# One decoder layer: RMSNorm, four token mixers, projections and gated feed-forward

A Trainium2 kernel in Tile, and a series of changes to it. Each change is traced through the code, then its result is given.

The kernel keeps activations feature-major in `xT` and holds the scaled input as a float32r pair in `u`, a rounded part and its remainder. `stage_through` streams 1024-column chunks of `wall` through `raw`, ScalarE copies out the rounded part `hi`, VectorE subtracts to get `lo`, and TensorE accumulates the products in PSUM banks from `acc()`. While the projection blocks run, `side` steps generators that emit the gated linear attention, forgetting attention, pooling and convolution work, whose results go into `y`. The output projection is added to the residual in `xT`, the mixer pools close, and `hT` then holds the gated feed-forward activations for the down projection. Tile orders the engines by tracked reads and writes, and by releasing a slot once every access of its tile is done.

## The inputs

The reference program's inputs, by name, type and shape:

~~~text
x: float32 [1, 256, 2048]
norm_mix_g: float32 [1, 2048]
w_in: float32 [1, 2048, 5140]
conv_w: float32 [1, 3, 1, 512]
pool_w: float32 [1, 4, 128, 128]
pool_scale: float32 [1, 512]
gla_w_decay: float32 [1, 16, 256]
gla_b_decay: float32 [1, 256]
gla_out_g: float32 [1, 128]
fox_q_g: float32 [1, 128]
fox_k_g: float32 [1, 128]
fox_b_f: float32 [1, 4]
w_out: float32 [1, 2048, 2048]
norm_ffn_g: float32 [1, 2048]
w_gate: float32 [1, 2048, 5632]
w_up: float32 [1, 2048, 5632]
w_down: float32 [1, 5632, 2048]
~~~

## The kernel

This version passes the check below.

~~~python
from contextlib import ExitStack
import numpy as np
import concourse.bass as bass
import concourse.tile as tile
from concourse import mybir
from concourse._compat import with_exitstack
F32 = mybir.dt.float32
BF16 = mybir.dt.bfloat16
F32R = mybir.dt.float32r
U8 = mybir.dt.uint8
AF = mybir.ActivationFunctionType
ALU = mybir.AluOpType
AX = mybir.AxisListType
P = 128
T = 256
D = 2048
KT = D // P
FF = 5632
FT = FF // P
EPS = 1e-6
LOOK = 3
AHEAD = 200
WARM = 10
LEVELS = (32, 16, 8, 4, 2, 1)
CB, CC, CH, PU = 0, 512, 1024, 1536
GQ, GK, GV, GG, GA = 2048, 2304, 2560, 3072, 3584
FQ, FK, FV, FGATE = 3600, 4112, 4624, 5136
P_G1, P_G2, P_CONV, P_PSC, P_BDEC, P_OUTG, P_FQG, P_FKG, P_BF = 0, 16, 32, 44, 48, 50, 51, 52, 53
NPAR = 54
C_ID, C_ONE, C_CAUS, C_RST, C_CNT, NCON = 0, 128, 384, 640, 896, 960
def shape_constants():
    c = np.zeros((P, NCON), np.float32)
    i = np.arange(P)
    s, t = i[:, None], i[None, :]
    c[:, C_ID:C_ID + P] = s == t
    c[:, C_ONE:C_ONE + T] = 1.0
    c[:, C_CAUS + P:C_CAUS + T] = np.where(t <= s, 0.0, -1e30)
    c[:, C_RST:C_RST + T] = (np.arange(T) % 64) != 0
    for g in range(4):
        n = 2 << g
        c[:, C_CNT + 16 * g:C_CNT + 16 * (g + 1)] = np.float32(1.0) / np.minimum(np.arange(16) + 1, n).astype(np.float32)
    m = [(s // (2 * h) == t // (2 * h)) & (s // h != t // h) for h in LEVELS]
    m.append((s < 64) & (t >= 64))
    return c, np.stack(m, axis=1).astype(np.float32)
@with_exitstack
def trunk_kernel(ctx: ExitStack, tc: tile.TileContext, a, out):
    nc = tc.nc
    V, S, PE = nc.vector, nc.scalar, nc.tensor
    keep = ctx.enter_context(tc.tile_pool(name="keep", bufs=1))
    wpool = ctx.enter_context(tc.tile_pool(name="wpool", bufs=4))
    ev = ctx.enter_context(tc.tile_pool(name="ev", bufs=2))
    psA = ctx.enter_context(tc.tile_pool(name="psA", bufs=6, space=bass.MemoryType.PSUM))
    psM = ctx.enter_context(tc.tile_pool(name="psM", bufs=2, space=bass.MemoryType.PSUM))
    def acc():
        return psA.tile([P, 512], F32, name="acc")
    def misc():
        return psM.tile([P, 512], F32, name="misc")
    xT = keep.tile([P, KT, T], F32, name="xT")
    u = keep.tile([P, KT, 2, T], F32R, name="u")
    rb = keep.tile([P, T], F32, name="rb")
    con = keep.tile([P, NCON], F32, name="con")
    par = keep.tile([P, NPAR], F32, name="par")
    rcol = keep.tile([P, 2], F32, name="rcol")
    mixer = ExitStack()
    mx = mixer.enter_context(tc.tile_pool(name="mx", bufs=1))
    k4 = mixer.enter_context(tc.tile_pool(name="k4", bufs=7))
    k2 = mixer.enter_context(tc.tile_pool(name="k2", bufs=2))
    y = mx.tile([P, KT, 2, T], F32R, name="y")
    msk = mx.tile([P, 7, P], U8, name="msk")
    wdec = mx.tile([16, T], F32, name="wdec")
    poolw = mx.tile([P, 4, P], F32, name="poolw")
    wsm = y[:, 0:4].rearrange("p a b t -> p (a b t)").rearrange("p (k c) -> p k c", k=KT)
    wsm_raw = k2.tile([P, KT, 20], F32, name="wsm_raw", tag="ar", bufs=2)
    ident = con[:, C_ID:C_ID + P]
    ones = con[:, C_ONE:C_ONE + P]
    staged = {}
    issued = [0]
    total = a["wall"].shape[0]
    def stage_through(n, ahead=AHEAD, parts=1):
        while issued[0] <= min(n, total - 1):
            i = issued[0]
            raw = wpool.tile([P, 1024], F32, name="raw", bufs=4)
            hi, lo = [wpool.tile([P, 1040], F32R, name=f"{v}{i % 4}", bufs=1)[:, :1024] for v in ("hi", "lo")]
            with tc.high_priority(offset=ahead):
                for q in range(parts):
                    c = slice(q * 1024 // parts, (q + 1) * 1024 // parts)
                    nc.sync.dma_start(out=raw[:, c], in_=a["wall"][i][:, c])
                    S.copy(out=hi[:, c], in_=raw[:, c])
                    V.tensor_tensor(out=lo[:, c], in0=raw[:, c], in1=hi[:, c].bitcast(F32), op=ALU.subtract)
            staged[i] = (hi, lo)
            issued[0] += 1
    tasks, others = [], []
    used = [0]
    def side(n, queue=tasks):
        while n > 0 and queue:
            try:
                next(queue[0])
                n -= 1
            except StopIteration:
                queue.pop(0)
    def next_chunk():
        i = used[0]
        used[0] += 1
        stage_through(i + LOOK)
        return staged.pop(i)
    def block_fm(rhs, order, steps=0, tail=False):
        b = [acc(), acc()]
        n = len(order)
        for c0 in range(0, n, 4):
            hi, lo = next_chunk()
            hi = hi.rearrange("p (k c) -> p k c", k=4)
            lo = lo.rearrange("p (k c) -> p k c", k=4)
            if not tail:
                turns = [(kk, m) for kk in range(4) for m in range(2)]
                def whole():
                    for kk, m in turns:
                        PE.matmul(b[m], lhsT=hi[:, kk, m * P:(m + 1) * P], rhs=rhs[:, order[c0 + kk]],
                                  start=c0 + kk == 0, stop=c0 + kk == n - 1)
                def rest():
                    for kk, m in turns:
                        PE.matmul(b[m][:, T:], lhsT=lo[:, kk, m * P:(m + 1) * P], rhs=rhs[:, order[c0 + kk], 0],
                                  start=False, stop=False, skip_group_check=True)
                for f in (rest, whole) if c0 + 4 == n else (whole, rest):
                    f()
            if tail:
                turns = [(kk, m) for kk in range(4) for m in range(2)]
                if c0 + 4 == n:
                    turns = [(kk, m) for m in range(2) for kk in range(4)]
                for kk, m in turns:
                    k = order[c0 + kk]
                    cs = slice(m * P, (m + 1) * P)
                    o = b[m][:, :T]
                    PE.matmul(o, lhsT=hi[:, kk, cs], rhs=rhs[:, k, 0], start=c0 + kk == 0, stop=False)
                    PE.matmul(o, lhsT=hi[:, kk, cs], rhs=rhs[:, k, 1], start=False, stop=False)
                    PE.matmul(o, lhsT=lo[:, kk, cs], rhs=rhs[:, k, 0], start=False, stop=c0 + kk == n - 1)
            side(steps)
            side(1, others)
        return b
    def block_lead():
        banks = [acc(), acc()]
        for c in range(KT // 2):
            hi, lo = [v.rearrange("p (k c) -> p k c", k=2) for v in next_chunk()]
            for kk in range(2):
                k = 2 * c + kk
                for part, h in ((hi, 0), (hi, 1), (lo, 0)):
                    for m in range(4):
                        PE.matmul(banks[m // 2][:, (m % 2) * T:(m % 2 + 1) * T], lhsT=part[:, kk, m * P:(m + 1) * P],
                                  rhs=u[:, k, h], start=k == 0 and m % 2 == 0 and part is hi and h == 0,
                                  stop=k == KT - 1 and part is lo, skip_group_check=True)
            if c > 2:
                side(1)
        return [b.rearrange("p (m t) -> p m t", m=2) for b in banks]
    def block_tm(steps=0):
        b = [acc(), acc()]
        for c0 in range(0, KT, 2):
            hi, lo = next_chunk()
            hi = hi.rearrange("p (k c) -> p k c", k=2)
            lo = lo.rearrange("p (k c) -> p k c", k=2)
            for kk in range(2):
                k = c0 + kk
                for t in range(2):
                    ts = slice(t * P, (t + 1) * P)
                    PE.matmul(b[t], lhsT=u[:, k, 0, ts], rhs=hi[:, kk], start=k == 0, stop=False)
                    PE.matmul(b[t], lhsT=u[:, k, 1, ts], rhs=hi[:, kk], start=False, stop=False)
                    PE.matmul(b[t], lhsT=u[:, k, 0, ts], rhs=lo[:, kk], start=False, stop=k == KT - 1)
            side(steps)
            side(1, others)
        return b
    def halves(bank):
        t1 = ev.tile([P, T], F32, name="t1")
        S.copy(out=t1, in_=bank[:, T:])
        t2 = ev.tile([P, T], F32, name="t2")
        V.tensor_tensor(out=t2, in0=bank[:, :T], in1=t1, op=ALU.add)
        return t2
    def split_into(dst, src):
        S.copy(out=dst[:, 0], in_=src)
        V.tensor_tensor(out=dst[:, 1], in0=src, in1=dst[:, 0].bitcast(F32), op=ALU.subtract)
    def split_scaled(dst, src, scale):
        S.activation(out=dst[:, 0], in_=src, func=AF.Copy, scale=scale)
        V.scalar_tensor_tensor(out=dst[:, 1], in0=src, scalar=scale, in1=dst[:, 0].bitcast(F32),
                               op0=ALU.mult, op1=ALU.subtract)
    def rsqrt_of(dst, src, pool, mul, n):
        w = pool.tile([P, 64 if pool is ev else 3 * n], F32, name=f"rs{n}")
        v, r, q = [w[:, i * n:(i + 1) * n] for i in range(3)]
        V.tensor_scalar(out=v, in0=src, scalar1=mul, scalar2=EPS, op0=ALU.mult, op1=ALU.add)
        S.activation(out=r, in_=v, func=AF.Sqrt)
        V.reciprocal(out=r, in_=r)
        V.tensor_tensor(out=q, in0=r, in1=r, op=ALU.mult)
        V.scalar_tensor_tensor(out=q, in0=q, scalar=-0.5, in1=v, op0=ALU.mult, op1=ALU.mult)
        V.scalar_tensor_tensor(out=dst, in0=q, scalar=1.5, in1=r, op0=ALU.add, op1=ALU.mult)
    def token_rstd(sq):
        ps = misc()
        for t in range(2):
            PE.matmul(ps[:, t:t + 1], lhsT=sq[:, t * P:(t + 1) * P], rhs=con[:, C_ONE:C_ONE + 1], start=True, stop=True)
        rsqrt_of(rcol, ps[:, 0:2], ev, 1.0 / D, 2)
        yield
        yield
        ps2 = misc()
        for t in range(2):
            dg = ev.tile([P, P], F32, name="dg", bufs=1)
            V.tensor_scalar(out=dg, in0=ident, scalar1=rcol[:, t:t + 1], scalar2=None, op0=ALU.mult)
            PE.matmul(ps2[:, t * P:(t + 1) * P], lhsT=ones, rhs=dg, start=True, stop=True)
        S.copy(out=rb, in_=ps2[:, :T])
        yield
    first = tc.high_priority(offset=1000)
    first.__enter__()
    idle = k2.tile([P, 512], BF16, name="idle", tag="ee", bufs=1)
    V.memset(idle, 0.0)
    S.copy(out=rcol, in_=idle[:, 0:2])
    warm = misc()
    for i in range(WARM):
        PE.matmul(warm, lhsT=idle[:, 0:P], rhs=idle, start=True, stop=True)
    def split_u(k):
        g = par[:, P_G1 + k:P_G1 + k + 1]
        S.activation(out=u[:, k, 0], in_=xT[:, k], func=AF.Copy, scale=g)
        V.scalar_tensor_tensor(out=u[:, k, 1], in0=xT[:, k], scalar=g, in1=u[:, k, 0].bitcast(F32),
                               op0=ALU.mult, op1=ALU.subtract)
    nc.scalar.dma_start(out=par, in_=a["par"])
    V.memset(wsm.bitcast(F32), 0.0)
    for j in range(KT // 2):
        for ks in (slice(0, 1), slice(1, 2)) if j == 0 else (slice(2 * j, 2 * j + 2),):
            nc.sync.dma_start(out=xT[:, ks], in_=a["xT"][:, ks])
            if ks.start == 0:
                stage_through(0, 0, 2)
            for k in range(ks.start, ks.stop):
                split_u(k)
        stage_through(j, 0, 2)
    nc.sync.dma_start(out=wsm_raw, in_=a["wsm"])
    stage_through(8, 0)
    nc.sync.dma_start(out=con, in_=a["con"])
    first.__exit__(None, None, None)
    nc.sync.dma_start(out=wdec, in_=a["wdec"])
    sq = mx.tile([P, T], F32, name="sq")
    bs = acc()
    def first_norm():
        for j in range(4):
            part = k4.tile([P, 4, T], F32, name="sqp", tag="k4")
            S.activation(out=part, in_=xT[:, 4 * j:4 * j + 4], func=AF.Square)
            if j == 0:
                total_sq = part
            else:
                V.tensor_tensor(out=total_sq, in0=total_sq, in1=part, op=ALU.add)
            yield
        half = total_sq[:, 0:2]
        V.tensor_tensor(out=half, in0=half, in1=total_sq[:, 2:4], op=ALU.add)
        V.tensor_tensor(out=sq, in0=half[:, 0], in1=half[:, 1], op=ALU.add)
    def split_small():
        for c, w, s0 in ((0, 16, 0), (32, 4, 16)):
            S.copy(out=wsm[:, :, c:c + w], in_=wsm_raw[:, :, s0:s0 + w])
            V.tensor_tensor(out=wsm[:, :, 64 + c:64 + c + w], in0=wsm_raw[:, :, s0:s0 + w],
                            in1=wsm[:, :, c:c + w].bitcast(F32), op=ALU.subtract)
    def log_sigmoid(m, e, part, shape):
        S.activation(out=e, in_=e, func=AF.Exp, scale=-1.0)
        yield
        z = k2.tile(shape, F32, name="lsz", tag="qe", bufs=2)[part]
        V.tensor_scalar(out=z, in0=e, scalar1=2.0, scalar2=None, op0=ALU.add)
        w = k2.tile(shape, F32, name="lsw", tag="ke", bufs=2)[part]
        V.reciprocal(out=w, in_=z)
        yield
        yield
        yield
        yield
        V.tensor_tensor(out=z, in0=e, in1=w, op=ALU.mult)
        V.tensor_tensor(out=w, in0=z, in1=z, op=ALU.mult)
        yield
        V.tensor_scalar(out=e, in0=w, scalar1=1.0 / 13, scalar2=None, op0=ALU.mult)
        for c in (11, 9, 7, 5, 3):
            V.scalar_tensor_tensor(out=e, in0=e, scalar=1.0 / c, in1=w, op0=ALU.add, op1=ALU.mult)
            yield
        V.scalar_tensor_tensor(out=e, in0=e, scalar=1.0, in1=z, op0=ALU.add, op1=ALU.mult)
        V.scalar_tensor_tensor(out=m, in0=e, scalar=-2.0, in1=m, op0=ALU.mult, op1=ALU.add)
        yield
    gqT = k2.tile([P, 2, T], F32, name="gqT", bufs=1)
    gkT = k2.tile([P, 2, T], F32, name="gkT", bufs=1)
    cum = k2.tile([P, 2, T], F32, name="cum", bufs=1)
    pt = [k2.tile([P, 4, P], F32, name=f"pt{i}", bufs=1) for i in range(3)]
    fmin = mx.tile([36, T], F32, name="fmin")
    fe = fcum = mx.tile([36, T], F32, name="fe")
    fhl = [mx.tile([36, T], F32R, name=f"fhl{i}") for i in range(2)]
    sel = mx.tile([36, 512], F32R, name="sel")
    fcol = mx.tile([P, 2, 4], F32, name="fcol")
    fsel = slice(32, 36)
    def gates():
        t1 = k2.tile([36, 512], F32, name="sm1", tag="qe", bufs=2)
        S.copy(out=t1, in_=bs[64:100])
        t2 = k2.tile([36, 512], F32, name="sm2", tag="ke", bufs=2)
        V.tensor_tensor(out=t2, in0=bs[0:36], in1=t1, op=ALU.add)
        z = k2.tile([36, T], F32, name="smz", tag="qe", bufs=2)
        V.tensor_tensor(out=z, in0=t2[:, :T], in1=t2[:, T:], op=ALU.add)
        V.tensor_tensor(out=z, in0=z, in1=rb[0:36], op=ALU.mult)
        yield
        fs = slice(32, 36)
        bf = par[fs, P_BF:P_BF + 1]
        V.tensor_scalar(out=fmin[fs], in0=z[fs], scalar1=bf, scalar2=0.0, op0=ALU.add, op1=ALU.min)
        S.activation(out=fe[fs], in_=z[fs], func=AF.Abs, bias=bf)
        ps = misc()
        for f in range(2):
            PE.matmul(ps[:, f * T:(f + 1) * T], lhsT=wdec[:, f * P:(f + 1) * P], rhs=z[0:16], start=True, stop=True)
        m = k2.tile([P, 2, T], F32, name="gm", tag="ar", bufs=2)
        e = k2.tile([P, 2, T], F32, name="ge", tag="ee", bufs=1)
        for f in range(2):
            bd = par[:, P_BDEC + f:P_BDEC + f + 1]
            pf = ps[:, f * T:(f + 1) * T]
            V.tensor_scalar(out=m[:, f], in0=pf, scalar1=bd, scalar2=0.0, op0=ALU.add, op1=ALU.min)
            S.activation(out=e[:, f], in_=pf, func=AF.Abs, bias=bd)
        yield
        yield from log_sigmoid(m, e, slice(0, P), [P, 2, T])
        for f in range(2):
            V.tensor_tensor_scan(out=cum[:, f], data0=con[:, C_RST:C_RST + T], data1=m[:, f], initial=0.0,
                                 op0=ALU.mult, op1=ALU.add)
        yield
    def forget():
        fs = slice(32, 36)
        yield from log_sigmoid(fmin[fs], fe[fs], fs, [36, T])
        V.tensor_tensor_scan(out=fcum[fs], data0=con[fs, C_ONE:C_ONE + T], data1=fmin[fs], initial=0.0,
                             op0=ALU.mult, op1=ALU.add)
        V.tensor_scalar(out=sel[fs].rearrange("p (h q) -> p h q", h=4),
                        in0=ident[fs, 32:36, None].broadcast_to([4, 4, P]), scalar1=-1.0, scalar2=None, op0=ALU.mult)
        V.tensor_copy(out=fhl[0][fs], in_=fcum[fs])
        V.tensor_tensor(out=fhl[1][fs], in0=fcum[fs], in1=fhl[0][fs].bitcast(F32), op=ALU.subtract)
        yield
        yield
        ps = misc()
        for t in range(2):
            PE.transpose(out=ps[:, t * 4:t * 4 + 4], in_=fcum[fs, t * P:(t + 1) * P], identity=ident[fs, 32:36])
        V.tensor_copy(out=fcol.rearrange("p t h -> p (t h)"), in_=ps[:, 0:8])
        yield
    def scores(qe, ke, pairs):
        banks = [misc(), misc()]
        for n, (st, tt) in enumerate(pairs):
            for h in range(4):
                b = slice(64 * (h % 2), 64 * (h % 2) + 64)
                c = 2 * n + h // 2
                PE.matmul(banks[h % 2][:, c * P:(c + 1) * P], lhsT=ke[b, h // 2, st * P:(st + 1) * P],
                          rhs=qe[b, h // 2, tt * P:(tt + 1) * P], start=True, stop=True)
        return [x[:, :2 * len(pairs) * P].rearrange("p (c t) -> p c t", t=P) for x in banks]
    def gla():
        V.tensor_copy(out=msk, in_=msk_raw)
        a64 = None
        args = [(gqT, gkT)]
        for li in range(9):
            if li < 8:
                ar = k2.tile([P, 2, T], F32, name="ar", bufs=2)
                if li < 6:
                    h = LEVELS[li]
                    cv = cum.rearrange("p f (n two h) -> p (f n) two h", two=2, h=h)
                    av = ar.rearrange("p f (n two h) -> p (f n) two h", two=2, h=h)
                    ref = cv[:, :, 0, h - 1:h].broadcast_to([P, T // h, h])
                    V.tensor_tensor(out=av[:, :, 0], in0=ref, in1=cv[:, :, 0], op=ALU.subtract)
                    V.tensor_tensor(out=av[:, :, 1], in0=cv[:, :, 1], in1=ref, op=ALU.subtract)
                else:
                    cv = cum.rearrange("p f (c t) -> p f c t", c=4)
                    av = ar.rearrange("p f (c t) -> p f c t", c=4)
                    def last(c):
                        return cv[:, :, c, 63:64].broadcast_to([P, 2, 64])
                    if li == 6:
                        for c in (0, 2):
                            V.tensor_tensor(out=av[:, :, c], in0=last(c), in1=cv[:, :, c], op=ALU.subtract)
                            V.tensor_copy(out=av[:, :, c + 1], in_=cv[:, :, c + 1])
                        a64 = av
                    else:
                        V.tensor_tensor(out=av[:, :, 0], in0=a64[:, :, 0], in1=last(1), op=ALU.add)
                        V.tensor_tensor(out=av[:, :, 1], in0=last(1), in1=cv[:, :, 1], op=ALU.subtract)
                        V.tensor_copy(out=av[:, :, 2], in_=cv[:, :, 2])
                        V.tensor_tensor(out=av[:, :, 3], in0=cv[:, :, 3], in1=last(2), op=ALU.add)
                yield
                ee = k2.tile([P, 2, T], F32, name="ee", bufs=1)
                S.activation(out=ee, in_=ar, func=AF.Exp, scale=1.0 / 16)
                qe = k2.tile([P, 2, T], F32, name="qe", bufs=2)
                V.tensor_tensor(out=qe, in0=gqT, in1=ee, op=ALU.mult)
                yield
                ke = k2.tile([P, 2, T], F32, name="ke", bufs=2)
                V.tensor_tensor(out=ke, in0=gkT, in1=ee, op=ALU.mult)
                args.append((qe, ke))
                yield
            if li == 1:
                yield
                yield
            qa, ka = args.pop(0)
            if li < 8:
                for ps, dst in zip(scores(qa, ka, ((0, 0), (1, 1))), pt):
                    if li == 0:
                        V.tensor_tensor(out=dst, in0=ps, in1=ident[:, None, :].broadcast_to([P, 4, P]), op=ALU.mult)
                    else:
                        V.copy_predicated(out=dst, mask=msk[:, li - 1][:, None, :].broadcast_to([P, 4, P]), data=ps)
                    yield
            else:
                for ps, e in zip(scores(qa, ka, ((0, 1),)), range(2)):
                    S.copy(out=pt[2][:, 2 * e:2 * e + 2], in_=ps)
                yield
    def head_rstd(dst, src, n):
        s2 = k2.tile([P, n, P], F32, name="hsq", tag="ar", bufs=2)
        S.activation(out=s2, in_=src, func=AF.Square)
        V.tensor_reduce(out=dst, in_=s2, axis=AX.X, op=ALU.add)
    def gla_out(gv, sgg):
        ob = k4.tile([P, 2, 4, P], F32, name="ob", tag="k4")
        ss = mx.tile([P, 8], F32, name="gss")
        for t in range(2):
            ps = misc()
            for h in range(4):
                o = ps[:, h * P:(h + 1) * P]
                vs = slice(h * P, (h + 1) * P)
                if t == 0:
                    PE.matmul(o, lhsT=pt[h % 2][:, h // 2], rhs=gv[:, 0, vs], start=True, stop=True)
                else:
                    PE.matmul(o, lhsT=pt[2][:, 2 * (h % 2) + h // 2], rhs=gv[:, 0, vs], start=True, stop=False)
                    PE.matmul(o, lhsT=pt[h % 2][:, 2 + h // 2], rhs=gv[:, 1, vs], start=False, stop=True)
            S.copy(out=ob[:, t], in_=ps.rearrange("p (h v) -> p h v", h=4))
            head_rstd(ss[:, 4 * t:4 * t + 4], ob[:, t], 4)
            yield
        rs = mx.tile([P, 8], F32, name="grs")
        rsqrt_of(rs, ss, mx, 1.0 / P, 8)
        for _ in range(8):
            yield
        obv = ob.rearrange("p t h v -> p (t h) v")
        V.tensor_tensor(out=sgg, in0=sgg, in1=obv, op=ALU.mult)
        yield
        V.tensor_tensor(out=obv, in0=sgg, in1=rs[:, :, None].broadcast_to([P, 8, P]), op=ALU.mult)
        yield
        yield
        yield
        yield
        yield
        og = par[:, P_OUTG:P_OUTG + 1]
        for h in range(4):
            ps = misc()
            for t in range(2):
                PE.transpose(out=ps[:, t * P:(t + 1) * P], in_=ob[:, t, h], identity=ident)
            split_scaled(y[:, 8 + h], ps[:, :T], og)
            yield
    def fox_qk(qk, qkT):
        ss = mx.tile([P, 16], F32, name="fss")
        for i in range(4):
            head_rstd(ss[:, 4 * i:4 * i + 4], qk[i // 2][:, i % 2].rearrange("p (h d) -> p h d", h=4), 4)
            yield
        rs = mx.tile([P, 16], F32, name="frs")
        rsqrt_of(rs, ss, mx, 1.0 / P, 16)
        for _ in range(3):
            yield
        for i in range(2):
            qn = k4.tile([P, 8, P], F32, name="qn", tag="k4")
            V.tensor_tensor(out=qn, in0=qk[i].rearrange("p t (h d) -> p (t h) d", h=4),
                            in1=rs[:, 8 * i:8 * i + 8, None].broadcast_to([P, 8, P]), op=ALU.mult)
            yield
            yield
            yield
            qT = k4.tile([P, 4, T], F32, name="qT", tag="k4")
            g = par[:, P_FQG + i:P_FQG + i + 1]
            for h in range(4):
                ps = misc()
                for t in range(2):
                    PE.transpose(out=ps[:, t * P:(t + 1) * P], in_=qn[:, t * 4 + h], identity=ident)
                if i == 0:
                    V.tensor_scalar(out=qT[:, h], in0=ps[:, :T], scalar1=g, scalar2=float(P) ** -0.5,
                                    op0=ALU.mult, op1=ALU.mult)
                else:
                    S.activation(out=qT[:, h], in_=ps[:, :T], func=AF.Copy, scale=g)
                yield
            qkT.append(qT)
    def fox(qkT, fv):
        qT, kT = qkT
        mxv = mx.tile([P, 2, 4], F32, name="mxv")
        sm = mx.tile([P, 2, 4], F32, name="sm")
        fs = slice(32, 36)
        fb = k4.tile([P, 4, T], F32, name="fb", tag="k4")
        for e in range(2):
            ps = misc()
            for h in (2 * e, 2 * e + 1):
                for i in range(2):
                    PE.matmul(ps[:, (h % 2) * T:(h % 2 + 1) * T], lhsT=sel[fs, h * P:(h + 1) * P], rhs=fhl[i][fs],
                              start=i == 0, stop=i == 1)
            S.copy(out=fb[:, 2 * e:2 * e + 2], in_=ps.rearrange("p (h s) -> p h s", h=2))
            yield
        pr = []
        caus = con[:, None, C_CAUS + P:C_CAUS + T].broadcast_to([P, 4, P])
        for t in range(2):
            n = (t + 1) * P
            if t:
                lg = k4.tile([P, 4, n], F32, name="lg1", tag="k4")
            else:
                lg = k2.tile([P, 4, n], F32, name="lg0", tag="ke", bufs=2)
            V.tensor_tensor(out=lg[:, :, t * P:], in0=fb[:, :, t * P:n], in1=caus, op=ALU.add)
            if t:
                V.tensor_copy(out=lg[:, :, :P], in_=fb[:, :, :P])
            yield
            for h in range(4):
                ps = misc()
                PE.matmul(ps[:, :n], lhsT=qT[:, h, t * P:(t + 1) * P], rhs=kT[:, h, :n], start=True, stop=True)
                V.scalar_tensor_tensor(out=lg[:, h], in0=ps[:, :n], scalar=fcol[:, t, h:h + 1], in1=lg[:, h],
                                       op0=ALU.add, op1=ALU.add)
                yield
            V.tensor_reduce(out=mxv[:, t], in_=lg, axis=AX.X, op=ALU.max)
            yield
            yield
            V.tensor_tensor(out=lg, in0=lg, in1=mxv[:, t, :, None].broadcast_to([P, 4, n]), op=ALU.subtract)
            S.activation(out=lg, in_=lg, func=AF.Exp)
            yield
            yield
            V.tensor_reduce(out=sm[:, t], in_=lg, axis=AX.X, op=ALU.add)
            V.reciprocal(out=sm[:, t], in_=sm[:, t])
            yield
            yield
            V.tensor_tensor(out=lg, in0=lg, in1=sm[:, t, :, None].broadcast_to([P, 4, n]), op=ALU.mult)
            pr.append(lg)
            yield
            yield
        yield
        pT0 = k4.tile([P, 4, T], F32, name="pT0", tag="k4")
        pT1 = k2.tile([P, 4, P], F32, name="pT1", tag="qe", bufs=2)
        for h in range(5):
            if h < 4:
                ps = misc()
                PE.transpose(out=ps[:, 0:P], in_=pr[0][:, h], identity=ident)
                PE.transpose(out=ps[:, P:2 * P], in_=pr[1][:, h, 0:P], identity=ident)
                PE.transpose(out=ps[:, 2 * P:3 * P], in_=pr[1][:, h, P:], identity=ident)
                S.copy(out=pT0[:, h], in_=ps[:, :T])
                S.copy(out=pT1[:, h], in_=ps[:, T:T + P])
                yield
            if h:
                ps = misc()
                hs = slice((h - 1) * P, h * P)
                PE.matmul(ps[:, 0:T], lhsT=fv[:, 0, hs], rhs=pT0[:, h - 1], start=True, stop=False)
                PE.matmul(ps[:, P:T], lhsT=fv[:, 1, hs], rhs=pT1[:, h - 1], start=False, stop=True)
                split_into(y[:, 11 + h], ps[:, :T])
                yield
    def pool(pp):
        ps2 = [mx.tile([P, 16 + T], F32, name=f"psum{e}") for e in range(2)]
        for e in range(2):
            V.memset(ps2[e][:, 0:16], 0.0)
        for i in range(4):
            src = pp[:, i]
            for e in range(i + 1):
                s = ps2[e % 2]
                d = 1 << e
                V.tensor_tensor(out=s[:, 16:], in0=src[:, 16:], in1=src[:, 16 - d:16 + T - d], op=ALU.add)
                src = s
                if e % 2:
                    yield
            df = k2.tile([P, T], F32, name="df", tag="ar", bufs=2)
            V.scalar_tensor_tensor(out=df[:, 16:], in0=s[:, 32:], scalar=1.0 / (2 * d), in1=pp[:, i, 32:],
                                   op0=ALU.mult, op1=ALU.subtract)
            V.tensor_tensor(out=df[:, :16], in0=s[:, 16:32], in1=con[:, C_CNT + 16 * i:C_CNT + 16 * i + 16],
                            op=ALU.mult)
            V.tensor_tensor(out=df[:, :16], in0=df[:, :16], in1=pp[:, i, 16:32], op=ALU.subtract)
            yield
            yield
            ps = misc()
            PE.matmul(ps[:, :T], lhsT=poolw[:, i], rhs=df, start=True, stop=True)
            split_scaled(y[:, 4 + i], ps[:, :T], par[:, P_PSC + i:P_PSC + i + 1])
            yield
    every = list(range(KT))
    def twice(row):
        return row[:, None, :].broadcast_to([P, 2, T])
    def fm(dst, steps):
        b = block_fm(u, every, steps)
        for m in range(2):
            V.tensor_tensor(out=dst[m], in0=halves(b[m]), in1=rb, op=ALU.mult)
    def tm(name, steps, func=AF.Copy):
        d = k4.tile([P, 2, 512], F32, name=name, tag="k4")
        b = block_tm(steps)
        for t in range(2):
            S.activation(out=d[:, t], in_=b[t], func=func, scale=rcol[:, t:t + 1])
        return d
    tasks.append(first_norm())
    lead = block_lead()
    def finish_gq():
        split_small()
        yield from token_rstd(sq)
        V.scalar_tensor_tensor(out=gqT, in0=lead[0], scalar=0.125, in1=twice(rb), op0=ALU.mult, op1=ALU.mult)
        V.tensor_tensor(out=gkT, in0=lead[1], in1=twice(rb), op=ALU.mult)
        yield
    def small():
        for k in range(KT):
            PE.matmul(bs, lhsT=wsm[:, k], rhs=u[:, k], start=k == 0, stop=k == KT - 1)
        yield
    tasks.append(finish_gq())
    tasks.append(small())
    tasks.append(gates())
    msk_raw = k4.tile([P, 7, P], F32, name="msk_raw", tag="k4")
    nc.sync.dma_start(out=msk_raw, in_=a["msk"])
    tasks.append(gla())
    gv = tm("gv", 2)
    sgg = tm("sgg", 2, AF.Silu)
    tasks.append(gla_out(gv, sgg.rearrange("p t (h v) -> p (t h) v", h=4)))
    tasks.append(forget())
    fq = tm("fq", 3)
    fk = tm("fk", 3)
    qkT = []
    tasks.append(fox_qk((fq, fk), qkT))
    fv = tm("fv", 3)
    nc.sync.dma_start(out=poolw, in_=a["poolw"])
    tasks.append(fox(qkT, fv))
    pp = k4.tile([P, 4, 16 + T], F32, name="pp", tag="k4")
    V.memset(pp[:, :, 0:16], 0.0)
    for j in range(2):
        fm([pp[:, 2 * j + m, 16:] for m in range(2)], 2)
    others.append(pool(pp))
    cu = k4.tile([P, 4, 2 + T], F32, name="cu", tag="k4")
    V.memset(cu[:, :, 0:2], 0.0)
    for j in range(2):
        fm([cu[:, 2 * j + m, 2:] for m in range(2)], 2)
    for j in range(2):
        hb = k2.tile([P, 2, T], F32, name="hb", tag="ar", bufs=2)
        hb = [hb[:, m] for m in range(2)]
        fm(hb, 2)
        for m in range(2):
            V.tensor_tensor(out=cu[:, 2 * j + m, 2:], in0=cu[:, 2 * j + m, 2:], in1=hb[m], op=ALU.mult)
    cy = k4.tile([P, 4, T], F32, name="cy", tag="k4")
    def conv():
        for i in range(4):
            def wj(j):
                return par[:, P_CONV + 4 * j + i:P_CONV + 4 * j + i + 1]
            V.tensor_scalar(out=cy[:, i], in0=cu[:, i, 2:], scalar1=wj(2), scalar2=None, op0=ALU.mult)
            for j in range(2):
                V.scalar_tensor_tensor(out=cy[:, i], in0=cu[:, i, j:j + T], scalar=wj(j), in1=cy[:, i],
                                       op0=ALU.mult, op1=ALU.add)
                yield
    others.append(conv())
    for j in range(2):
        hb = k2.tile([P, 2, T], F32, name="hb", tag="ar", bufs=2)
        hb = [hb[:, m] for m in range(2)]
        fm(hb, 4)
        for m in range(2):
            i = 2 * j + m
            V.tensor_tensor(out=cy[:, i], in0=cy[:, i], in1=hb[m], op=ALU.mult)
            split_into(y[:, i], cy[:, i])
    side(10 ** 6)
    side(10 ** 6, others)
    order = list(range(8, 16)) + list(range(4, 8)) + list(range(4))
    for j in range(KT // 2):
        b = block_fm(y, order)
        for m in range(2):
            i = 2 * j + m
            t2 = halves(b[m])
            V.tensor_tensor(out=xT[:, i], in0=t2, in1=xT[:, i], op=ALU.add)
            split_scaled(u[:, i], xT[:, i], par[:, P_G2 + i:P_G2 + i + 1])
            s1 = k2.tile([P, T], F32, name="s1", tag="ar", bufs=2) if i else sq
            nc.gpsimd.tensor_tensor(out=s1, in0=xT[:, i], in1=xT[:, i], op=ALU.mult)
            if i:
                nc.gpsimd.tensor_tensor(out=sq, in0=sq, in1=s1, op=ALU.add)
    mixer.close()
    ffn = ctx.enter_context(tc.tile_pool(name="ffn", bufs=1))
    hT = ffn.tile([P, FT, 2, T], F32R, name="hT")
    def finish_h(j, b):
        gt = halves(b[0])
        V.tensor_tensor(out=gt, in0=gt, in1=rb, op=ALU.mult)
        S.activation(out=gt, in_=gt, func=AF.Silu)
        up = halves(b[1])
        V.tensor_tensor(out=up, in0=up, in1=rb, op=ALU.mult)
        V.tensor_tensor(out=up, in0=up, in1=gt, op=ALU.mult)
        split_into(hT[:, j], up)
        yield
    for j in range(FT):
        if j == 0:
            early = block_fm(u, every)
            tasks += [token_rstd(sq), finish_h(0, early)]
        else:
            tasks.append(finish_h(j, block_fm(u, every, 2)))
            if j > 1:
                side(10)
    side(10)
    for j in range(KT // 2):
        tail = j == KT // 2 - 1
        b = block_fm(hT, list(range(FT)), tail=tail)
        for m in range(2):
            i = 2 * j + m
            t2 = ev.tile([P, T], F32, name="t2") if tail else halves(b[m])
            V.tensor_tensor(out=t2, in0=b[m][:, :T] if tail else t2, in1=xT[:, i], op=ALU.add)
            nc.sync.dma_start(out=out[i * P:(i + 1) * P], in_=t2)
def pack_columns(w, groups, per):
    rows = w.shape[0]
    parts = []
    for cols in groups:
        v = np.concatenate([w[:, lo:hi] for lo, hi in cols], axis=1)
        v = v.reshape(rows // (per * P), per, P, v.shape[1]).transpose(0, 2, 1, 3)
        parts.append(v.reshape(v.shape[0], P, -1))
    return parts
def lay_out(inputs):
    f = {k: np.asarray(v) for k, v in inputs.items()}
    w_in, w_out, w_down = f["w_in"][0], f["w_out"][0], f["w_down"][0]
    w_gu = np.concatenate([f["w_gate"][0], f["w_up"][0]], axis=1)
    a = {}
    a["xT"] = f["x"][0].T.reshape(KT, P, T).transpose(1, 0, 2)
    par = np.zeros((P, NPAR), np.float32)
    par[:, P_G1:P_G1 + KT] = f["norm_mix_g"][0].reshape(KT, P).T
    par[:, P_G2:P_G2 + KT] = f["norm_ffn_g"][0].reshape(KT, P).T
    par[:, P_CONV:P_CONV + 12] = f["conv_w"][0].reshape(12, P).T
    par[:, P_PSC:P_PSC + 4] = f["pool_scale"][0].reshape(4, P).T
    par[:, P_BDEC:P_BDEC + 2] = f["gla_b_decay"][0].reshape(2, P).T
    par[:, P_OUTG] = f["gla_out_g"][0]
    par[:, P_FQG] = f["fox_q_g"][0]
    par[:, P_FKG] = f["fox_k_g"][0]
    par[32:36, P_BF] = f["fox_b_f"][0]
    a["par"] = par
    a["con"], a["msk"] = shape_constants()
    a["wdec"] = f["gla_w_decay"][0]
    a["poolw"] = f["pool_w"][0].transpose(1, 0, 2)
    small = np.concatenate([w_in[:, GA:GA + 16], w_in[:, FGATE:FGATE + 4]], axis=1)
    a["wsm"] = small.reshape(KT, P, 20).transpose(1, 0, 2)
    def wide(c0, n=1):
        return [[(c0 + 256 * i, c0 + 256 * (i + 1))] for i in range(n)]
    parts = pack_columns(w_in, [[(c, c + 512)] for c in (GQ, GV, GG, FQ, FK, FV)], 2)
    parts += pack_columns(w_in, wide(PU, 2) + wide(CC, 2) + wide(CH, 2) + wide(CB, 2), 4)
    rows = np.concatenate([w_out[1024:], w_out[512:1024], w_out[:512]], axis=0)
    parts += pack_columns(rows, wide(0, 8), 4)
    parts += pack_columns(w_gu, [[(j * P, (j + 1) * P), (FF + j * P, FF + (j + 1) * P)] for j in range(FT)], 4)
    parts += pack_columns(w_down, wide(0, 8), 4)
    a["wall"] = np.concatenate(parts, axis=0)
    return {k: np.ascontiguousarray(v) for k, v in a.items()}
def kernel(**inputs):
    import concourse.bacc as bacc
    from concourse.bass_utils import run_bass_kernel_spmd
    arrays = lay_out(inputs)
    nc = bacc.Bacc("TRN2", target_bir_lowering=False, num_devices=1)
    a = {k: nc.dram_tensor("in_" + k, v.shape, mybir.dt.from_np(v.dtype), kind="ExternalInput").ap()
         for k, v in arrays.items()}
    out = nc.dram_tensor("out_T", (D, T), F32, kind="ExternalOutput").ap()
    with tile.TileContext(nc) as tc:
        trunk_kernel(tc, a, out)
    r = run_bass_kernel_spmd(nc, [{"in_" + k: v for k, v in arrays.items()}], core_ids=[0])
    return np.ascontiguousarray(r.results[0]["out_T"].T)[None]
~~~

## The check

Each version is built for the chip and then run in the instruction-level simulator with its race detector on. The run must end, and the outputs must be finite and agree with the reference within bounds. A version can fail by a data race (a PSUM bank conflict among them), a semaphore race, a deadlock, NaN or inf, wrong values, a read of memory that it has not written, or a refusal by the build. The simulator fills memory that was never written with NaN and refuses most reads of bytes that still belong to an earlier tile. Tile gives a tile its slot at its first write; tiles of one tag take their slots in the order in which the code first writes them, while other ready work may be reordered; a deadlock over slots is found when the kernel is built.

## Change 1, to the kernel above

~~~diff
--- before.py
+++ after.py
@@ -137,19 +137,24 @@
             side(1, others)
         return b
     def block_lead():
-        banks = [acc(), acc()]
-        for c in range(KT // 2):
-            hi, lo = [v.rearrange("p (k c) -> p k c", k=2) for v in next_chunk()]
-            for kk in range(2):
-                k = 2 * c + kk
-                for part, h in ((hi, 0), (hi, 1), (lo, 0)):
-                    for m in range(4):
-                        PE.matmul(banks[m // 2][:, (m % 2) * T:(m % 2 + 1) * T], lhsT=part[:, kk, m * P:(m + 1) * P],
-                                  rhs=u[:, k, h], start=k == 0 and m % 2 == 0 and part is hi and h == 0,
-                                  stop=k == KT - 1 and part is lo, skip_group_check=True)
-            if c > 2:
-                side(1)
-        return [b.rearrange("p (m t) -> p m t", m=2) for b in banks]
+        b = [acc(), acc()]
+        for k0 in range(0, KT, 2):
+            if k0 % 4 == 0:
+                hi, lo = [v.rearrange("p (k c) -> p k c", k=4) for v in next_chunk()]
+            def whole():
+                for k in (k0, k0 + 1):
+                    for m in range(2):
+                        PE.matmul(b[m], lhsT=hi[:, k % 4, m * P:(m + 1) * P], rhs=u[:, k], start=k == 0,
+                                  stop=k == KT - 1)
+            def rest():
+                for k in (k0, k0 + 1):
+                    for m in range(2):
+                        PE.matmul(b[m][:, T:], lhsT=lo[:, k % 4, m * P:(m + 1) * P], rhs=u[:, k, 0], start=False,
+                                  stop=False, skip_group_check=True)
+            end = k0 + 2 == KT
+            for f in (rest, whole) if end else (whole, rest):
+                f()
+        return b
     def block_tm(steps=0):
         b = [acc(), acc()]
         for c0 in range(0, KT, 2):
@@ -180,14 +185,16 @@
         V.scalar_tensor_tensor(out=dst[:, 1], in0=src, scalar=scale, in1=dst[:, 0].bitcast(F32),
                                op0=ALU.mult, op1=ALU.subtract)
     def rsqrt_of(dst, src, pool, mul, n):
-        w = pool.tile([P, 64 if pool is ev else 3 * n], F32, name=f"rs{n}")
-        v, r, q = [w[:, i * n:(i + 1) * n] for i in range(3)]
+        v = pool.tile([P, n], F32, name=f"rs_v{n}")
         V.tensor_scalar(out=v, in0=src, scalar1=mul, scalar2=EPS, op0=ALU.mult, op1=ALU.add)
+        r = pool.tile([P, n], F32, name=f"rs_r{n}")
         S.activation(out=r, in_=v, func=AF.Sqrt)
         V.reciprocal(out=r, in_=r)
+        q = pool.tile([P, n], F32, name=f"rs_q{n}")
         V.tensor_tensor(out=q, in0=r, in1=r, op=ALU.mult)
-        V.scalar_tensor_tensor(out=q, in0=q, scalar=-0.5, in1=v, op0=ALU.mult, op1=ALU.mult)
-        V.scalar_tensor_tensor(out=dst, in0=q, scalar=1.5, in1=r, op0=ALU.add, op1=ALU.mult)
+        V.tensor_tensor(out=q, in0=q, in1=v, op=ALU.mult)
+        V.tensor_scalar(out=q, in0=q, scalar1=-0.5, scalar2=1.5, op0=ALU.mult, op1=ALU.add)
+        V.tensor_tensor(out=dst, in0=r, in1=q, op=ALU.mult)
     def token_rstd(sq):
         ps = misc()
         for t in range(2):
@@ -410,8 +417,7 @@
             yield
         rs = mx.tile([P, 8], F32, name="grs")
         rsqrt_of(rs, ss, mx, 1.0 / P, 8)
-        for _ in range(8):
-            yield
+        yield
         obv = ob.rearrange("p t h v -> p (t h) v")
         V.tensor_tensor(out=sgg, in0=sgg, in1=obv, op=ALU.mult)
         yield
@@ -435,8 +441,7 @@
             yield
         rs = mx.tile([P, 16], F32, name="frs")
         rsqrt_of(rs, ss, mx, 1.0 / P, 16)
-        for _ in range(3):
-            yield
+        yield
         for i in range(2):
             qn = k4.tile([P, 8, P], F32, name="qn", tag="k4")
             V.tensor_tensor(out=qn, in0=qk[i].rearrange("p t (h d) -> p (t h) d", h=4),
~~~

The change rewrites block_lead to take 256-column chunks with the correction products in a bank half of their own, spells out rsqrt_of with separate tiles, and shortens two runs of yields. Two things are to be checked: whether the chunks block_lead takes from wall have the layout and count its slices assume, and whether the banks it returns have the shape and sums finish_gq reads as gqT and gkT.

`lay_out` packs the first part of `wall` with `[[(c, c + 512)] for c in (GQ, GV, GG, FQ, FK, FV)], 2`. A chunk therefore holds two 128-row tiles of 512 columns, and q with k fills chunks 0 to 7. The new `block_lead` calls `next_chunk()` only at `k0` = 0, 4, 8 and 12 and views each chunk with `k=4`. In chunk 0, slice 1 is then columns 256 to 511 of row tile 0, the k weights, yet it is multiplied by `u[:, 1]`. Weights and activations disagree from k = 1 on. Four chunks are also left over, so the `gv` block starts at chunk 4, inside q and k, and every later block is displaced by four.

`whole` puts `hi` times both halves of `u[:, k]` into columns 0:256 and 256:512, and `rest` adds the `lo` product to 256:512. `return b` hands back flat banks with the halves unsummed. `finish_gq` scales `lead[0]` into `gqT`, so `gqT[:, 1]` receives correction terms instead of q columns 128 to 255, and `gkT` takes `b[1]`, summed from columns 128 to 255 of each slice. This second fault meets sums already wrong.

Verdict: it gives wrong values.

Result: the version gave wrong values.

~~~text
output 0 (1, 256, 2048): relative error 1.429e+00 (under 2e-2 is asked for); farthest at (0, 210, 1941): -402.8832092285156 for 475.5914001464844
~~~

## Change 2, to the kernel above

~~~diff
--- before.py
+++ after.py
@@ -217,19 +217,21 @@
                                op0=ALU.mult, op1=ALU.subtract)
     nc.scalar.dma_start(out=par, in_=a["par"])
     V.memset(wsm.bitcast(F32), 0.0)
-    for j in range(KT // 2):
-        for ks in (slice(0, 1), slice(1, 2)) if j == 0 else (slice(2 * j, 2 * j + 2),):
+    for j in range(4):
+        for h in (0, 2):
+            ks = slice(4 * j + h, 4 * j + h + 2)
             nc.sync.dma_start(out=xT[:, ks], in_=a["xT"][:, ks])
-            if ks.start == 0:
-                stage_through(0, 0, 2)
-            for k in range(ks.start, ks.stop):
-                split_u(k)
-        stage_through(j, 0, 2)
+            if h == 0:
+                stage_through(j, 0, 2)
+            split_u(4 * j + h)
+            split_u(4 * j + h + 1)
     nc.sync.dma_start(out=wsm_raw, in_=a["wsm"])
-    stage_through(8, 0)
+    first.__exit__(None, None, None)
     nc.sync.dma_start(out=con, in_=a["con"])
-    first.__exit__(None, None, None)
     nc.sync.dma_start(out=wdec, in_=a["wdec"])
+    msk_raw = k4.tile([P, 7, P], F32, name="msk_raw", tag="k4")
+    nc.sync.dma_start(out=msk_raw, in_=a["msk"])
+    nc.sync.dma_start(out=poolw, in_=a["poolw"])
     sq = mx.tile([P, T], F32, name="sq")
     bs = acc()
     def first_norm():
@@ -274,8 +276,9 @@
     gkT = k2.tile([P, 2, T], F32, name="gkT", bufs=1)
     cum = k2.tile([P, 2, T], F32, name="cum", bufs=1)
     pt = [k2.tile([P, 4, P], F32, name=f"pt{i}", bufs=1) for i in range(3)]
+    fcum = mx.tile([36, T], F32, name="fcum")
     fmin = mx.tile([36, T], F32, name="fmin")
-    fe = fcum = mx.tile([36, T], F32, name="fe")
+    fe = mx.tile([36, T], F32, name="fe")
     fhl = [mx.tile([36, T], F32R, name=f"fhl{i}") for i in range(2)]
     sel = mx.tile([36, 512], F32R, name="sel")
     fcol = mx.tile([P, 2, 4], F32, name="fcol")
~~~

The change regroups the opening loads of xT and weight chunks, ends the first priority block sooner, adds earlier loads of msk_raw and poolw, and gives fcum its own tile. Two things are to be checked: whether the msk_raw that gla reads is a loaded tile still owning its k4 slot, and whether all pools open together, with fcum added to mx, fit in an SBUF partition.

The early `msk_raw` takes a `k4` slot and is filled by its DMA. The lines before `tasks.append(gla())` still run `msk_raw = k4.tile([P, 7, P], F32, name="msk_raw", tag="k4")` and load it again. `gla` is a generator, so `V.tensor_copy(out=msk, in_=msk_raw)` runs only when `side` steps it and reads the second binding, a loaded tile that keeps its slot until that copy. The first tile has no reader and is released after its DMA. This place holds.

Per partition, `keep` takes 53 KiB, `wpool` 16 + 8 × 4160 bytes = 48.5 KiB, `ev` 5 KiB and `k4` 7 × 4352 bytes = 29.75 KiB. `mx` held 45.5625 KiB with `fe` and `fcum` as one tile; `fcum = mx.tile([36, T], F32, name="fcum")` reserves 1 KiB more on every partition, giving 46.5625. These sum to 182.8125 KiB.

`k2` is opened last. Its six single tiles take 12 KiB, `ar`, `qe` and `ke` 4 KiB each and `ee` 2 KiB, which is 26. The total is 208.8125 KiB. The Trainium skill (SBUF — State Buffer) leaves about 208 KiB usable, so `k2` has no room.

Verdict: the build refuses it.

Result: the version was refused by the build.

~~~text
ValueError: Not enough space for pool "k2" with 26 kb per partition, max_allocated=0 in MemoryType.SB. There was 25.03125 kb per partition left
  Pool allocated at kernel.py:67
  line 722, in kernel: trunk_kernel(tc, a, out)
~~~

## Change 3, to the kernel above

~~~diff
--- before.py
+++ after.py
@@ -197,7 +197,7 @@
         yield
         ps2 = misc()
         for t in range(2):
-            dg = ev.tile([P, P], F32, name="dg", bufs=1)
+            dg = ev.tile([P, P], F32, name="dg")
             V.tensor_scalar(out=dg, in0=ident, scalar1=rcol[:, t:t + 1], scalar2=None, op0=ALU.mult)
             PE.matmul(ps2[:, t * P:(t + 1) * P], lhsT=ones, rhs=dg, start=True, stop=True)
         S.copy(out=rb, in_=ps2[:, :T])
~~~

The change drops bufs=1 from the dg tile in token_rstd, so dg takes the ev pool's default of two buffers. Two things are to be checked: whether each dg slot is rewritten only after the matmul into ps2 that reads it, and whether the ev pool with the second dg buffer fits in SBUF beside keep, wpool and the mixer pools.

In `token_rstd` each pass of `for t in range(2):` writes one `dg` by `V.tensor_scalar` and reads it by `PE.matmul(ps2[:, t * P:(t + 1) * P], lhsT=ones, rhs=dg, start=True, stop=True)`. With two buffers the passes t = 0 and t = 1 use separate slots. The generator runs twice, so the third `dg` takes the first slot again, and Tile lets it be written only after the matmul that read the earlier tile. This place holds.

Per partition, `ev` now holds `t1` and `t2` twice at 1 KiB (4 KiB), `rs2` twice at 256 bytes and `dg` twice at 512 bytes: 5.5 KiB. Beside it stand `keep` with 53 KiB, `wpool` with 48.5, `mx` with 45.5625 and `k4` with 7 × 4352 bytes = 29.75. That is 182.3125 KiB.

`k2`, the last mixer pool, needs 12 KiB for its single tiles, 12 for `ar`, `qe` and `ke`, and 2 for `ee`, so 26. The total is 208.3125 KiB, above the 208 that the Trainium skill (SBUF — State Buffer) gives as usable; `k2` cannot be placed.

Verdict: the build refuses it.

Result: the version was refused by the build.

~~~text
ValueError: Not enough space for pool "k2" with 26 kb per partition, max_allocated=0 in MemoryType.SB. There was 25.53125 kb per partition left
  Pool allocated at kernel.py:67
  line 719, in kernel: trunk_kernel(tc, a, out)
~~~

## Change 4, to the kernel above

~~~diff
--- before.py
+++ after.py
@@ -80,7 +80,8 @@
         while issued[0] <= min(n, total - 1):
             i = issued[0]
             raw = wpool.tile([P, 1024], F32, name="raw", bufs=4)
-            hi, lo = [wpool.tile([P, 1040], F32R, name=f"{v}{i % 4}", bufs=1)[:, :1024] for v in ("hi", "lo")]
+            hi = wpool.tile([P, 1024], F32R, name="hi")
+            lo = wpool.tile([P, 1024], F32R, name="lo")
             with tc.high_priority(offset=ahead):
                 for q in range(parts):
                     c = slice(q * 1024 // parts, (q + 1) * 1024 // parts)
@@ -110,18 +111,20 @@
             hi, lo = next_chunk()
             hi = hi.rearrange("p (k c) -> p k c", k=4)
             lo = lo.rearrange("p (k c) -> p k c", k=4)
-            if not tail:
-                turns = [(kk, m) for kk in range(4) for m in range(2)]
-                def whole():
-                    for kk, m in turns:
-                        PE.matmul(b[m], lhsT=hi[:, kk, m * P:(m + 1) * P], rhs=rhs[:, order[c0 + kk]],
-                                  start=c0 + kk == 0, stop=c0 + kk == n - 1)
-                def rest():
-                    for kk, m in turns:
-                        PE.matmul(b[m][:, T:], lhsT=lo[:, kk, m * P:(m + 1) * P], rhs=rhs[:, order[c0 + kk], 0],
-                                  start=False, stop=False, skip_group_check=True)
-                for f in (rest, whole) if c0 + 4 == n else (whole, rest):
-                    f()
+            for kk in range(4):
+                k = order[c0 + kk]
+                first, last = c0 + kk == 0, c0 + kk == n - 1
+                if tail:
+                    continue
+                for m in range(2):
+                    cs = slice(m * P, (m + 1) * P)
+                    def whole():
+                        PE.matmul(b[m], lhsT=hi[:, kk, cs], rhs=rhs[:, k], start=first, stop=last)
+                    def rest():
+                        PE.matmul(b[m][:, T:], lhsT=lo[:, kk, cs], rhs=rhs[:, k, 0], start=False, stop=False,
+                                  skip_group_check=True)
+                    for f in (whole, rest) if first else (rest, whole):
+                        f()
             if tail:
                 turns = [(kk, m) for kk in range(4) for m in range(2)]
                 if c0 + 4 == n:
@@ -186,8 +189,9 @@
         S.activation(out=r, in_=v, func=AF.Sqrt)
         V.reciprocal(out=r, in_=r)
         V.tensor_tensor(out=q, in0=r, in1=r, op=ALU.mult)
-        V.scalar_tensor_tensor(out=q, in0=q, scalar=-0.5, in1=v, op0=ALU.mult, op1=ALU.mult)
-        V.scalar_tensor_tensor(out=dst, in0=q, scalar=1.5, in1=r, op0=ALU.add, op1=ALU.mult)
+        V.tensor_tensor(out=q, in0=q, in1=v, op=ALU.mult)
+        V.tensor_scalar(out=q, in0=q, scalar1=-0.5, scalar2=1.5, op0=ALU.mult, op1=ALU.add)
+        V.tensor_tensor(out=dst, in0=r, in1=q, op=ALU.mult)
     def token_rstd(sq):
         ps = misc()
         for t in range(2):
@@ -197,7 +201,7 @@
         yield
         ps2 = misc()
         for t in range(2):
-            dg = ev.tile([P, P], F32, name="dg", bufs=1)
+            dg = ev.tile([P, P], F32, name="dg")
             V.tensor_scalar(out=dg, in0=ident, scalar1=rcol[:, t:t + 1], scalar2=None, op0=ALU.mult)
             PE.matmul(ps2[:, t * P:(t + 1) * P], lhsT=ones, rhs=dg, start=True, stop=True)
         S.copy(out=rb, in_=ps2[:, :T])
@@ -410,7 +414,7 @@
             yield
         rs = mx.tile([P, 8], F32, name="grs")
         rsqrt_of(rs, ss, mx, 1.0 / P, 8)
-        for _ in range(8):
+        for _ in range(4):
             yield
         obv = ob.rearrange("p t h v -> p (t h) v")
         V.tensor_tensor(out=sgg, in0=sgg, in1=obv, op=ALU.mult)
~~~

The change rotates hi and lo as 1024-wide wpool tiles, interleaves the whole and rest matmuls in block_fm, rewrites the end of rsqrt_of, double-buffers dg and drops four yields in gla_out. Two things are to be checked: whether each bank's start=True matmul precedes every rest accumulation into b[m][:, T:], and whether the resized hi, lo and dg allocations fit in SBUF with the other pools.

In `block_fm`, `first` is true only at `c0 + kk == 0`. There `(whole, rest)` is called for each `m`, so `whole` writes all 512 columns of `b[m]` with `start=True` before `rest` adds to `b[m][:, T:]`. For every later `kk` both carry `start=False`. At the last `kk`, `rest` comes before the `whole` with `stop=last`. The closures are called inside the same iteration, so `kk`, `m` and `cs` are current. Matmuls complete in program order (the Trainium skill, TensorE: Matmul & The Clock Gate), so no clear falls on an earlier `lo` product. Tail blocks skip this loop by `continue`.

`hi` and `lo` take the pool's four buffers of 4096 bytes each: 32 KiB, and with `raw` `wpool` is 48 KiB. The second `dg` makes `ev` 5.5 KiB. With `keep` 53, `mx` 45.5625, `k4` 29.75 and `k2` 26, the sum is 207.8125 KiB against about 208 usable. The widened saving on `hi` and `lo`, 8 × 64 bytes, equals the 512 bytes of the added `dg`.

The three closing lines of `rsqrt_of` still form r times (1.5 - 0.5 v r²). With four buffers of one name chunk i + 4 takes a slot that an earlier chunk has freed, where the names by `i % 4` tied it to the slot of chunk i. The four dropped yields bring the later steps of `gla_out` forward in the code; the queue still runs its tasks one after another, and Tile still tracks every access.

Verdict: it passes the check.

Result: the version passed the check.

## Change 5, on top of change 4

This one passes the check and is taken as given; a later change starts from it.

~~~diff
--- before.py
+++ after.py
@@ -189,9 +189,8 @@
         S.activation(out=r, in_=v, func=AF.Sqrt)
         V.reciprocal(out=r, in_=r)
         V.tensor_tensor(out=q, in0=r, in1=r, op=ALU.mult)
-        V.tensor_tensor(out=q, in0=q, in1=v, op=ALU.mult)
-        V.tensor_scalar(out=q, in0=q, scalar1=-0.5, scalar2=1.5, op0=ALU.mult, op1=ALU.add)
-        V.tensor_tensor(out=dst, in0=r, in1=q, op=ALU.mult)
+        V.scalar_tensor_tensor(out=q, in0=q, scalar=-0.5, in1=v, op0=ALU.mult, op1=ALU.mult)
+        V.scalar_tensor_tensor(out=dst, in0=q, scalar=1.5, in1=r, op0=ALU.add, op1=ALU.mult)
     def token_rstd(sq):
         ps = misc()
         for t in range(2):
~~~

## Change 6, on top of change 5

~~~diff
--- before.py
+++ after.py
@@ -80,8 +80,7 @@
         while issued[0] <= min(n, total - 1):
             i = issued[0]
             raw = wpool.tile([P, 1024], F32, name="raw", bufs=4)
-            hi = wpool.tile([P, 1024], F32R, name="hi")
-            lo = wpool.tile([P, 1024], F32R, name="lo")
+            hi, lo = [wpool.tile([P, 1040], F32R, name=f"{v}{i % 4}", bufs=1)[:, :1024] for v in ("hi", "lo")]
             with tc.high_priority(offset=ahead):
                 for q in range(parts):
                     c = slice(q * 1024 // parts, (q + 1) * 1024 // parts)
@@ -200,7 +199,7 @@
         yield
         ps2 = misc()
         for t in range(2):
-            dg = ev.tile([P, P], F32, name="dg")
+            dg = ev.tile([P, P], F32, name="dg", bufs=1)
             V.tensor_scalar(out=dg, in0=ident, scalar1=rcol[:, t:t + 1], scalar2=None, op0=ALU.mult)
             PE.matmul(ps2[:, t * P:(t + 1) * P], lhsT=ones, rhs=dg, start=True, stop=True)
         S.copy(out=rb, in_=ps2[:, :T])
~~~

The change gives hi and lo 1040-wide single-buffer tiles named by i % 4, sliced to 1024 columns, and returns dg to one buffer. Two things are to be checked: whether each hi, lo and dg slot can be freed by its matmuls before its next first write, and whether the widened hi and lo with the single dg fit in SBUF beside the other open pools.

`next_chunk` runs `stage_through(i + LOOK)` with `LOOK = 3`, so chunks i to i + 3 are staged when chunk i is used, one per name. The opening goes further, to chunk 8, before `block_lead` writes a matmul. Chunk 4's first write to `hi0` then waits for chunk 0's matmuls. Those need chunk 0's `hi` and `lo`, `u[:, 0]` and `u[:, 1]`, all coded before chunk 4 is staged, and two free `acc` banks. Chunks 5 to 7 wait on 1 to 3 in the same way. Chunk 8 waits on chunk 4, whose rows 8 and 9 of `u` are also split earlier. For `dg`, the t = 1 write waits for the t = 0 matmul, which needs only `ones`, the first `dg` and `ps2`. No wait closes a circle.

The eight 4160-byte tiles take 32.5 KiB, so `wpool` is 48.5; one `dg` leaves `ev` at 5. With `keep` 53, `mx` 45.5625, `k4` 29.75 and `k2` 26, the sum is 207.8125 KiB of about 208 usable, the same as before the change. After `mixer.close()`, `hT` adds 88 to 106.5, giving 194.5.

Verdict: it passes the check.

Result: the version passed the check.

## Change 7, on top of change 4

~~~diff
--- before.py
+++ after.py
@@ -80,8 +80,7 @@
         while issued[0] <= min(n, total - 1):
             i = issued[0]
             raw = wpool.tile([P, 1024], F32, name="raw", bufs=4)
-            hi = wpool.tile([P, 1024], F32R, name="hi")
-            lo = wpool.tile([P, 1024], F32R, name="lo")
+            hi, lo = [wpool.tile([P, 1040], F32R, name=f"{v}{i % 4}", bufs=1)[:, :1024] for v in ("hi", "lo")]
             with tc.high_priority(offset=ahead):
                 for q in range(parts):
                     c = slice(q * 1024 // parts, (q + 1) * 1024 // parts)
~~~

The change replaces the rotating hi and lo tiles of stage_through with 1040-wide single-buffer tiles named by i % 4 and sliced to 1024 columns. Two things are to be checked: whether the eight widened tiles fit in SBUF beside the double-buffered dg and the other open pools, and whether the matmuls reading chunk i can release its hi and lo before chunk i + 4 is written.

`wpool.tile([P, 1040], F32R, name=f"{v}{i % 4}", bufs=1)` makes eight tiles, `hi0` to `hi3` and `lo0` to `lo3`, of 1040 × 4 = 4160 bytes each. The slice `[:, :1024]` narrows the view, not the allocation, so they take 32.5 KiB, and four `raw` buffers bring `wpool` to 48.5. In the version it starts from, `dg` keeps the default two buffers: `ev` is 4 KiB for `t1` and `t2`, 0.5 for `rs2` and 1 for `dg`, so 5.5.

With `keep` at 53 KiB, `mx` at 45.5625 and `k4` at 7 × 4352 bytes = 29.75, the pools before `k2` take 182.3125 KiB. `k2` needs 26: 12 for its six single tiles, 12 for `ar`, `qe` and `ke`, and 2 for `ee`. The total of 208.3125 KiB is above the 208 left of 224 KiB after the 16 KiB descriptor scratch.

Slot release is in order: after the opening, `stage_through(i + LOOK)` with `LOOK = 3` stages chunk i + 4 only after chunk i's matmuls are coded, and in the opening chunk 4 waits on matmuls that need nothing from it. The build stops at `k2`, which has no room.

Verdict: the build refuses it.

Result: the version was refused by the build.

~~~text
ValueError: Not enough space for pool "k2" with 26 kb per partition, max_allocated=0 in MemoryType.SB. There was 25.53125 kb per partition left
  Pool allocated at kernel.py:67
  line 722, in kernel: trunk_kernel(tc, a, out)
~~~
